# A change to a kernel

A Trainium2 kernel in raw Bass. Each change is traced through the code before it is run; then its result is given, and at the end why.

## The inputs

From the reference program:

~~~python
D_MODEL = 1024
BATCH = 1
SEQ = 512
DEPTH = 2
ROPE_THETA = 10000.0
QBLOCK = 128
NORM_EPS = 1e-6
NEG_INF = -1e30
MLA_HEADS = 8
MLA_Q_LORA = 384
MLA_KV_LORA = 256
MLA_NOPE = 64
MLA_ROPE = 32
MLA_V = 64
SWA_HEADS = 8
SWA_KV_HEADS = 2
SWA_HD = 64
SWA_WINDOW = 128
DIFF_HEADS = 4
DIFF_HD = 64
FOX_HEADS = 8
FOX_HD = 64
FORGET_BIAS_MEAN = 3.0
EVEN_WIDTH = MLA_HEADS * MLA_V + SWA_HEADS * SWA_HD
ODD_WIDTH = DIFF_HEADS * 2 * DIFF_HD + FOX_HEADS * FOX_HD
EVEN_SPLITS = [MLA_Q_LORA, MLA_KV_LORA, MLA_ROPE, SWA_HEADS * SWA_HD,
               SWA_KV_HEADS * SWA_HD, SWA_KV_HEADS * SWA_HD, EVEN_WIDTH]
ODD_SPLITS = [DIFF_HEADS * 2 * DIFF_HD, DIFF_HEADS * 2 * DIFF_HD, DIFF_HEADS * 2 * DIFF_HD,
              FOX_HEADS * FOX_HD, FOX_HEADS * FOX_HD, FOX_HEADS * FOX_HD, FOX_HEADS, ODD_WIDTH]
EVEN_IN = sum(EVEN_SPLITS)
ODD_IN = sum(ODD_SPLITS)
N_MIXERS = 2
CONV_WIDTH = 31
HGRN_HEADS = 8
HGRN_DK = D_MODEL // HGRN_HEADS
CHUNK = 64
D_FF = 4 * D_MODEL
def setup_inputs(seed=0):
    out = dict(first_inputs(seed))
    for name, value in second_inputs(seed + 1).items():
        if name != "x":
            out[name + "_2"] = value
    return out
def setup_inputs(seed=0):
    import zlib
    import numpy as np
    out = dict(_drawn_inputs(seed))
    spreads = {}
    factors = {'b_ada': 2.865,
     'g_pre': 4.902,
     'g_post': 6.233,
     'ev_q_norm': 8.0,
     'ev_kv_norm': 8.0,
     'ev_sinks': 8.0,
     'od_subln': 34.402,
     'norm1_g_2': 4.009,
     'ada_b_2': 2.728,
     'conv_dw_b_2': 21.962,
     'conv_ln_g_2': 5.139,
     'conv_ln_b_2': 43.147,
     'hgrn_lb_logits_2': 8.0,
     'hgrn_gn_g_2': 6.204,
     'norm2_g_2': 4.842}
    for name, (base, spread) in spreads.items():
        noise = np.random.default_rng([zlib.crc32(name.encode()), seed]).standard_normal(out[name].shape)
        drawn = base * np.exp(spread * noise) if base else spread * noise
        out[name] = __import__('jax').numpy.asarray(drawn.astype(out[name].dtype))
    for name, factor in factors.items():
        out[name] = (out[name] * factor).astype(out[name].dtype)
    return out
~~~

## The kernel

This version passes the check below. Parts that the changes do not touch are left out, as marked.

~~~python
import numpy as np
import concourse.bass as bass
from concourse import mybir
from contextlib import ExitStack
F32, F32R, BF16, U8 = mybir.dt.float32, mybir.dt.float32r, mybir.dt.bfloat16, mybir.dt.uint8
ALU, ACT, AX = mybir.AluOpType, mybir.ActivationFunctionType, mybir.AxisListType
P, S, D = 128, 512, 1024
C = D // P
NT = S // P
RING = 4
AHEAD = RING - 1
ADA_RING = 2
# ... lines 13 to 20 left out
    at, where = 0, {}
# ... lines 22 to 36 left out
        at, n = TABLES[name]
# ... lines 38 to 78 left out
        at, n = VECTORS[name]
# ... lines 80 to 99 left out
    ev, od, hg, ci = I["ev_w_in"][0], I["od_w_in"][0], I["hgrn_w_in_2"][0], I["conv_w_in_2"][0]
# ... lines 101 to 137 left out
class Signal:
    def __init__(self, sem):
        self.sem, self.total = sem, 0
    def take(self, n):
        m = Mark(self.sem, self.total)
        self.total += n
        return m
class Mark:
    def __init__(self, sem, base):
        self.sem, self.base = sem, base
    def at(self, k, less=0):
        return k + (self.base - less)
def build(nc, x_in, vec_in, tab_in, mask_in, w_in, ada_in, out, upto=99):
    ctx = ExitStack()
    with ctx:
        sems = {}
        free_places = {"evacuated_act": RING, "evacuated_dve": RING, "a_split": 2, "glu": 2}
        def signal(name):
            if name not in sems:
                sems[name] = Signal(ctx.enter_context(nc.semaphore(name)))
                sems[name].total = free_places.get(name, 0)
            return sems[name]
        def sb(name, shape, dt=F32):
            return ctx.enter_context(nc.sbuf_tensor(name, shape, dt))
        XT = sb("xT", [P, C, S])
        HH, HL = sb("h_hi", [P, C, S], F32R), sb("h_lo", [P, C, S], F32R)
        RAW = sb("w_raw", [P, RING, D])
        WH, WL = sb("w_hi", [P, RING, D], F32R), sb("w_lo", [P, RING, D], F32R)
        ADA = sb("ada_raw", [P, ADA_RING, D])
        VEC, TAB = sb("vectors", [P, NV]), sb("tables", [P, NTAB])
        MASKS = sb("level_masks", [P, 2, len(LEVELS), P], U8)
        MOD = sb("mod", [P, 24 + 24 + 48 + 48])
        COND = sb("cond", [P, 16])
        GAIN = sb("gains", [P, 64])
        BM = sb("masks_bf16", [P, 3, P], BF16)
        STAT = sb("stats", [P, 128])
# ... lines 174 to 177 left out
        def view(kb, shape, size=None):
            n = int(np.prod(shape))
            a = AR[:, int(kb * 256):int(kb * 256) + n]
            if len(shape) == 1:
                return a
            names = "abcd"[:len(shape)]
            return a.rearrange(f"p ({' '.join(names)}) -> p {' '.join(names)}", **{names[i]: shape[i] for i in range(len(shape))})
        bank = [ctx.enter_context(nc.psum_tensor(f"bank{i}", [P, S], F32)) for i in range(8)]
        proj_bank = bank[0:4]
        def vec(name, i=0, n=1):
            at, _ = VECTORS[name]
            return VEC[:, at + i:at + i + n]
# ... lines 190 to 199 left out
        w_lo_ready = ctx.enter_context(nc.semaphore("w_lo_ready"))
        tile_done = ctx.enter_context(nc.semaphore("tile_done"))
        ada_used = ctx.enter_context(nc.semaphore("ada_used"))
        out_sent = ctx.enter_context(nc.semaphore("out_sent"))
        class Own:
            def __init__(self, name):
                self.sem, self.n = ctx.enter_context(nc.semaphore(name)), 0
# ... lines 207 to 210 left out
        def split_hi(eng, slot, turn, n):
            eng.wait_ge(arrived[slot], 16 * turn + 16)
            eng.wait_ge(tile_done, n + 1)
            nc.scalar.activation(WH[:, slot, :], RAW[:, slot, :], ACT.Copy).then_inc(w_hi_ready, 1)
        def split_lo(eng, slot, n):
            eng.wait_ge(w_hi_ready, n + 1)
            nc.vector.tensor_tensor(WL[:, slot, :], RAW[:, slot, :], WH[:, slot, :].bitcast(F32), ALU.subtract).then_inc(w_lo_ready, 1)
# ... lines 218 to 229 left out
        class Project:
            def __init__(self, count, K, M, hi, lo, ready, evac, evac_engine="act", unrolled=False, rows=P, dve_work=None):
                self.n0, self.count, self.K, self.M, self.hi, self.lo = next_tile[0], count, K, M, hi, lo
                next_tile[0] += count
                self.dve_work = dve_work
                self.ready, self.evac, self.who, self.unrolled, self.rows = ready, evac, evac_engine, unrolled, rows
                self.free = signal("evacuated_" + evac_engine).take(count)
# ... lines 237 to 243 left out
            def pe(self, pe):
                for m, k in self.ready:
                    pe.wait_ge(m.sem, m.at(k))
                def body(n, t, slot, turn, j, half):
                    pe.wait_ge(w_lo_ready, n + 1 + RING)
                    pe.wait_ge(self.free.sem, self.free.at(t, less=RING - 1))
                    o = proj_bank[slot][0:self.M, :]
                    for k in range(self.K):
                        cols = slice(k * self.M, (k + 1) * self.M)
                        nc.tensor.matmul(o, WH[:, slot, cols], self.hi[:, k, :], start=(k == 0), stop=False)
                        nc.tensor.matmul(o, WH[:, slot, cols], self.lo[:, k, :], start=False, stop=False)
                        last = nc.tensor.matmul(o, WL[:, slot, cols], self.hi[:, k, :], start=False, stop=(k == self.K - 1))
                    last.then_inc(tile_done, 1)
                self.loop(pe, body)
            def act(self, act):
                def body(n, t, slot, turn, j, half):
                    ahead = (slot + AHEAD) % RING
                    if not isinstance(n, int) or n + AHEAD < N_TILES:
                        split_hi(act, ahead, turn + (1 if slot + AHEAD >= RING else 0), n + AHEAD)
                    if self.who == "act":
                        act.wait_ge(tile_done, n + 1 + RING)
                        self.evac(act, proj_bank[slot], t, j, half, self.free)
                self.loop(act, body)
            def dve(self, dve):
                def body(n, t, slot, turn, j, half):
                    if not isinstance(n, int) or n + AHEAD < N_TILES:
                        split_lo(dve, (slot + AHEAD) % RING, n + AHEAD)
                    if self.who == "dve":
                        dve.wait_ge(tile_done, n + 1 + RING)
                        self.evac(dve, proj_bank[slot], t, j, half, self.free)
# ... lines 274 to 279 stand in the diff
            return evac
        class Stage:
            def pe(self, e): pass
            def act(self, e): pass
            def dve(self, e): pass
        class FirstAda(Stage):
            def __init__(self):
                self.done, self.read = signal("ada_done").take(1), signal("mod_ready").take(1)
            def pe(self, pe):
                for t in range(ADA_FIRST):
                    if t % 4 == 0:
                        pe.wait_ge(first_ada[t // 4], 16)
                    for k in range(C):
                        last = nc.tensor.matmul(bank[5][:, t:t + 1], first_tiles[:, t, k * P:(k + 1) * P], COND[:, k:k + 1],
                                                start=(k == 0), stop=(k == C - 1))
                last.then_inc(self.done.sem, 1)
            def dve(self, dve):
                dve.wait_ge(self.done.sem, self.done.at(1))
                nc.vector.tensor_tensor(MOD[:, 0:ADA_FIRST], bank[5][:, 0:ADA_FIRST], vec("b_ada0", 0, ADA_FIRST), ALU.add).then_inc(self.read.sem, 1)
                dve.wait_ge(self.read.sem, self.read.at(1))
        first_tiles = view(0, (ADA_FIRST, D))
        def ada_tile(pe, a, column):
# ... lines 302 to 304 left out
            for k in range(C):
                last = nc.tensor.matmul(bank[3][:, column:column + 1], ADA[:, place % ADA_RING, k * P:(k + 1) * P], COND[:, cond + k:cond + k + 1],
                                        start=(k == 0), stop=(k == C - 1))
            last.then_inc(ada_used, 1)
        NS = 16
        def norm_scratch(kb):
            return view(kb, (2, S)), view(kb + 4, (2, S)), view(kb + 8, (2, S)), view(kb + 12, (S,)), view(kb + 14, (S,))
        class Norm(Stage):
            def __init__(self, src, n, gain, bias, hi, lo, at, scratch_kb=NS, ready=(), out=None, add=None, func=None, layer=False):
                self.src, self.n, self.gain, self.bias, self.hi, self.lo, self.at = src, n, gain, bias, hi, lo, at
                self.sq, self.t, self.h, self.rstd, self.mean = norm_scratch(scratch_kb)
                self.ready, self.out, self.addto, self.func, self.layer = ready, out, add, func, layer
                self.sq_ready, self.sq_used = signal("sq_ready").take(n), signal("sq_used").take(n + (n if layer else 0))
                self.std, self.t_ready = signal("std_ready").take(1), signal("normed").take(n)
                self.h_ready, self.split = signal("gained").take(0 if out else n), signal("h_split").take(0 if out else n)
                self.mean_ready = signal("mean_ready").take(1 if layer else 0)
                self.center = signal("centered").take(n if layer else 0)
            def pe(self, pe):
                for m, k in self.ready:
                    pe.wait_ge(m.sem, m.at(k))
                if self.layer:
                    for k in range(self.n):
                        last = nc.tensor.matmul(bank[6][:], ones, self.src[:, k, :], start=(k == 0), stop=(k == self.n - 1))
                        last.then_inc(self.sq_used.sem, 1)
# ... lines 329 to 395 left out
        def run(s):
            stages.append(s)
            return s
        class Do(Stage):
            def __init__(self, pe=None, act=None, dve=None):
                self._pe, self._act, self._dve = pe, act, dve
            def pe(self, e):
                if self._pe: self._pe(e)
            def act(self, e):
                if self._act: self._act(e)
            def dve(self, e):
                if self._dve: self._dve(e)
# ... lines 408 to 426 left out
        class Tokens(Stage):
            def __init__(self, items, ready=()):
                self.items, self.ready = items, ready
                self.done, self.copied = signal("v_transposed").take(len(items)), signal("v_copied").take(len(items))
            def pe(self, pe):
# ... lines 432 to 435 left out
                for i, (src, p0, w, dst) in enumerate(self.items):
# ... lines 437 to 439 left out
                    for t in range(NT):
                        last = nc.tensor.transpose(b[:, t * w:(t + 1) * w], src[:, t * P:(t + 1) * P], tab("ident", slice(p0, p0 + w), p0, w))
                    last.then_inc(self.done.sem, 1)
            def act(self, act):
                for i, (src, p0, w, dst) in enumerate(self.items):
                    act.wait_ge(self.done.sem, self.done.at(i + 1))
                    nc.scalar.activation(dst, bank[6 + i % 2][:, 0:NT * w].rearrange("p (t w) -> p t w", w=w), ACT.Copy).then_inc(self.copied.sem, 1)
        class Rope(Stage):
            def __init__(self, items, perm, cos, sin, t1, t2, ready=()):
                self.items, self.perm, self.cos, self.sin, self.t1, self.t2, self.ready = items, perm, cos, sin, t1, t2, ready
                self.rotated, self.roped = signal("rotated").take(len(items)), signal("roped").take(len(items))
# ... lines 451 to 458 left out
            def dve(self, dve):
                for m, k in self.ready:
                    dve.wait_ge(m.sem, m.at(k))
                for i, (z, rows) in enumerate(self.items):
                    dve_done(nc.vector.tensor_tensor(self.t1[rows, :], z, tab(self.cos, rows), ALU.mult))
                    dve.wait_ge(self.rotated.sem, self.rotated.at(i + 1))
                    dve_done(nc.vector.tensor_tensor(self.t2[rows, :], bank[4 + i % 2][rows, :], tab(self.sin, rows), ALU.mult))
                    dve.wait_ge(dve_done.sem, dve_done.n)
                    nc.vector.tensor_tensor(z, self.t1[rows, :], self.t2[rows, :], ALU.add).then_inc(self.roped.sem, 1)
                    dve.wait_ge(self.roped.sem, self.roped.at(i + 1))
        class Attention(Stage):
            def __init__(self, heads, scale, finish, e, pt, ready=(), window=False, sink=None, forget=None, lam=None, dv=64, ada=0):
                self.heads, self.scale, self.finish, self.E, self.PT = heads, scale, finish, e, pt
                self.ready, self.window, self.sink, self.forget, self.lam, self.dv = ready, window, sink, forget, lam, dv
                self.units = [(h, i) for h in range(len(heads)) for i in range(NT)]
                self.maps = len(heads[0][0])
                rows = len(self.units) * self.maps
                self.ada, self.rows, self.mod_ready = ada, rows, signal("mod_ready").take(1)
                self.per_out = 2 if dv == 64 else 1
                self.scored, self.max_ready = signal("scored").take(rows), signal("max_ready").take(rows)
                self.exp_ready, self.p_ready = signal("exp_ready").take(rows), signal("p_ready").take(len(self.units))
                self.turned, self.pt_ready = signal("turned").take(len(self.units)), signal("pt_ready").take(len(self.units))
                self.out_done = signal("out_done").take(len(self.units))
                self.out_read = signal("out_read").take(len(heads) // self.per_out)
            def keys(self, i):
                return range(i - 1 if self.window and i else 0, i + 1) if self.window else range(i + 1)
            def pe(self, pe):
# ... lines 486 to 489 left out
                for u in range(U + 2):
# ... lines 491 to 508 left out
                    if 1 <= u <= U:
# ... lines 510 to 515 left out
                        for a in range(n):
                            last = nc.tensor.transpose(bank[6][:, a * P:(a + 1) * P], self.E[:, (v * self.maps) % 4, a * P:(a + 1) * P], ident)
                        last.then_inc(self.turned.sem, 1)
                    if u >= 2:
# ... lines 520 to 527 left out
                        for a, j in enumerate(js):
                            last = nc.tensor.matmul(bank[7][p0:p0 + self.dv, i * P:(i + 1) * P], self.heads[h][1](j), self.PT[:, v % 2, a * P:(a + 1) * P],
                                                    start=(a == 0), stop=(a == len(js) - 1))
                        last.then_inc(self.out_done.sem, 1)
            def act(self, act):
                U = len(self.units)
                for u in range(U + 1):
                    if u < U:
                        h, i = self.units[u]
                        w = P * len(self.keys(i))
                        for m in range(self.maps):
# ... lines 539 to 542 left out
                            ins = nc.scalar.activation(self.E[:, r % 4, 0:w], bank[4 + r % 2][:, 0:w], ACT.Exp, bias=STAT[:, 8 + r % 4:9 + r % 4],
                                                       scale=self.scale, accum_out=STAT[:, 16 + r % 4:17 + r % 4])
# ... lines 545 to 558 left out
            def dve(self, dve):
# ... lines 560 to 567 left out
                for u in range(U + 3):
# ... lines 569 to 585 left out
                    if 1 <= u <= U:
# ... lines 587 to 589 left out
                        for m in range(self.maps):
# ... lines 591 to 598 left out
                            if m == 1:
                                dve_done(nc.vector.tensor_tensor(ri, ri, self.lam, ALU.mult))
                                dve.wait_ge(dve_done.sem, dve_done.n)
                                E1, E2 = self.E[:, (r - 1) % 4, 0:w], self.E[:, r % 4, 0:w]
# ... lines 603 to 628 left out
            def dve(d):
                nc.vector.tensor_tensor(GAIN[:, 8:16], MOD[:, 24 * l + 16:24 * l + 24], vec("g_post", 8 * l, 8), ALU.mult).then_inc(ready.sem, 1)
                d.wait_ge(ready.sem, ready.at(1))
            run(Do(None, None, dve))
        def mod_gain(l):
            at = 24 * l
            ready = signal("gains").take(1)
            def dve(d):
                nc.vector.scalar_tensor_tensor(GAIN[:, 0:8], MOD[:, at + 8:at + 16], 1.0, vec("g_pre", 8 * l, 8), ALU.add, ALU.mult).then_inc(ready.sem, 1)
                d.wait_ge(ready.sem, ready.at(1))
            def act(a):
                a.wait_ge(ready.sem, ready.at(1))
            run(Do(None, act, dve))
        def even_layer():
            run(FirstAda())
            mod_gain(0)
            n1 = run(Norm(XT, C, lambda k: GAIN[:, k:k + 1], lambda k: MOD[:, k:k + 1], HH, HL, 0))
            G, Q, KV, Z = view(0, (8, S)), view(16, (8, S)), view(32, (8, S)), view(48, (12, S))
            VM, VS = view(72, (NT, 8, 64)), view(80, (NT, P))
# ... lines 648 to 655 left out
            items = [(KV[64:128, h, :], 64, 64, VM[:, :, h, :]) for h in range(8)] + [(Z[:, 11, :], 0, P, VS)]
            tv = run(Tokens(items, ready=[(pk.free, 8)]))
# ... lines 658 to 675 left out
                                gated_finish(4, G, tmp, None), E, PT, ready=[(mla.out_read, 4)], window=True, sink=True, ada=48))
            gate_gain(0)
            Y = view(32, (8, S))
            yp = run(Project(8, C, P, HH, HL, [(swa.out_read, 4)], plain_evac(Y, 0)))
            np0 = run(Norm(Y, C, lambda k: GAIN[:, 8 + k:9 + k], None, None, None, 0, ready=[(yp.free, 8)],
                           out=lambda k: XT[:, k, :], add=lambda k: XT[:, k, :]))
# ... lines 682 to 691 stand in the diff
                for i in range(len(self.items)):
                    pe.wait_ge(self.squared.sem, self.squared.at(i + 1))
                    if i >= 2:
                        pe.wait_ge(self.rooted.sem, self.rooted.at(i - 1))
                    nc.tensor.matmul(bank[4 + i % 2][:], ones, self.sq[:, i % 2, :], start=True, stop=True).then_inc(self.summed.sem, 1)
            def act(self, act):
                for m, k in self.ready:
                    act.wait_ge(m.sem, m.at(k))
                for i, (src, gain, gate) in enumerate(self.items):
                    if i >= 2:
                        act.wait_ge(self.summed.sem, self.summed.at(i - 1))
                    nc.scalar.activation(self.sq[:, i % 2, :], src, ACT.Square).then_inc(self.squared.sem, 1)
                    act.wait_ge(self.summed.sem, self.summed.at(i + 1))
                    if i >= 2:
                        act.wait_ge(self.split.sem, self.split.at(i - 1))
                    nc.scalar.activation(self.r[:, i % 2, :], bank[4 + i % 2][:], ACT.Sqrt, bias=vec("eps"), scale=1.0 / P).then_inc(self.rooted.sem, 1)
            def dve(self, dve):
                for m, k in self.ready:
                    dve.wait_ge(m.sem, m.at(k))
                for i, (src, gain, gate) in enumerate(self.items):
                    dve.wait_ge(self.rooted.sem, self.rooted.at(i + 1))
                    r = self.r[:, i % 2, :]
                    dve_done(nc.vector.reciprocal(r, r))
# ... lines 715 to 726 stand in the diff
            mod_gain(1)
            n1 = run(Norm(XT, C, lambda k: GAIN[:, k:k + 1], lambda k: MOD[:, 24 + k:25 + k], HH, HL, 0, ready=[xready]))
            G, Z = view(0, (8, S)), view(16, (25, S))
            a1 = run(Project(25, C, P, HH, HL, [(n1.split, C)], plain_evac(Z, 0)))
            a2 = run(Project(8, C, P, HH, HL, [], plain_evac(G, 0, ACT.Silu)))
            DVT, FVT = view(66, (NT, 4 * P)), view(74, (NT, 4 * P))
            tv = run(Tokens([(Z[:, 17 + i, :], 0, P, (DVT if i < 4 else FVT)[:, :, (i % 4) * P:(i % 4 + 1) * P]) for i in range(8)], ready=[(a2.free, 8)]))
# ... lines 734 to 756 left out
            def forget_act(a):
# ... lines 758 to 760 left out
                nc.scalar.activation(NF, NF, ACT.Ln, bias=ones[0:8, 0:1], scale=1.0).then_inc(fa.sem, 1)
                a.wait_ge(fg.sem, fg.at(6))
                nc.scalar.activation(STAT[:, 42:44], STAT[:, 40:42], ACT.Exp).then_inc(fa.sem, 1)
# ... lines 764 to 775 left out
            hn = run(HeadNorm([(Z[:, h, :], vec("subln"), G[:, h, :]) for h in range(4)], HH, HL, 0, 50, 1.0 - lam_init, ready=[(fox.out_read, 4)]))
# ... lines 777 to 784 left out
            def dve(d):
                nc.vector.scalar_tensor_tensor(GAIN[:, 16:24], MOD[:, at + 8:at + 16], 1.0, vec("norm1", 8 * l, 8), ALU.add, ALU.mult).then_inc(ready.sem, 1)
                nc.vector.scalar_tensor_tensor(GAIN[:, 24:32], MOD[:, at + 32:at + 40], 1.0, vec("norm2", 8 * l, 8), ALU.add, ALU.mult).then_inc(ready.sem, 1)
                d.wait_ge(ready.sem, ready.at(2))
            run(Do(None, lambda a: a.wait_ge(ready.sem, ready.at(2)), dve))
        def residual(gate_at):
            def evac(eng, b, t, j, half, free):
                x = XT[:, bass.ds(t, 1), :].rearrange("p a s -> p (a s)")
                g = MOD[:, bass.ds(t + gate_at, 1)]
                nc.vector.scalar_tensor_tensor(x, b[:], g, x, ALU.mult, ALU.add).then_inc(free.sem, 1)
            return evac
        def mlp(l, xr):
# ... lines 797 to 800 left out
            for g in range(4):
                squared, a_hi, a_split = signal("a_squared").take(8), signal("a_hi").take(8), signal("a_split").take(8)
                relued = signal("relued").take(8)
                def evac(eng, b, t, j, half, free, squared=squared, a_split=a_split, relued=relued):
                    eng.wait_ge(a_split.sem, a_split.at(t, less=1))
                    nc.scalar.activation(R2[:, j % 2, :], b[:], ACT.Relu).then_inc(free.sem, 1)
                    eng.wait_ge(free.sem, free.at(t, less=-1))
                    nc.scalar.activation(A2[:, j % 2, :], R2[:, j % 2, :], ACT.Square).then_inc(squared.sem, 1)
                def work(eng, t, j, half, squared=squared, a_hi=a_hi, a_split=a_split):
                    eng.wait_ge(squared.sem, squared.at(t, less=-1))
                    nc.vector.tensor_copy(AH[:, bass.ds(t, 1), :].rearrange("p a s -> p (a s)"), A2[:, j % 2, :]).then_inc(a_hi.sem, 1)
                    eng.wait_ge(a_hi.sem, a_hi.at(t, less=-1))
                    nc.vector.tensor_tensor(AL[:, bass.ds(t, 1), :].rearrange("p a s -> p (a s)"), A2[:, j % 2, :],
                                            AH[:, bass.ds(t, 1), :].rearrange("p a s -> p (a s)").bitcast(F32), ALU.subtract).then_inc(a_split.sem, 1)
# ... lines 815 to 819 left out
        AH = nc.alloc_sbuf_tensor_at("a_hi_t", [P, 8, S], F32R, offset=arena_offset + 48 * 1024)
        AL = nc.alloc_sbuf_tensor_at("a_lo_t", [P, 8, S], F32R, offset=arena_offset + 64 * 1024)
        def conv_layer(xready):
            mod_gain2(0)
            n1 = run(Norm(XT, C, lambda k: GAIN[:, 16 + k:17 + k], lambda k: MOD[:, 48 + k:49 + k], HH, HL, 0, ready=[xready]))
# ... lines 825 to 827 left out
            def pad(d):
                nc.vector.memset(U[:, :, 0:PAD], 0.0).then_inc(padded.sem, 1)
                nc.vector.memset(U[:, :, PAD + S:W], 0.0).then_inc(padded.sem, 1)
# ... lines 831 to 833 left out
            def conv_evac(eng, b, t, j, half, free):
                if j % 2 == 0:
                    c = bass.ds(half, 1)
                    nc.scalar.activation(U[:, c, PAD:PAD + S].rearrange("p a s -> p (a s)"), b[:], ACT.Copy).then_inc(free.sem, 1)
                else:
                    eng.wait_ge(glu.sem, glu.at(half, less=1))
                    nc.scalar.activation(SG[:, j // 2, :], b[:], ACT.Sigmoid).then_inc(free.sem, 1)
            def conv_work(eng, t, j, half):
# ... lines 842 to 844 left out
                eng.wait_ge(pc.free.sem, pc.free.at(t, less=-1))
                u = U[:, bass.ds(c, 1), :].rearrange("p a s -> p (a s)")
                y = Y[:, bass.ds(c, 1), :].rearrange("p a s -> p (a s)")
                nc.vector.tensor_tensor(u[:, PAD:PAD + S], u[:, PAD:PAD + S], SG[:, j // 2, :], ALU.mult).then_inc(glu.sem, 1)
                eng.wait_ge(glu.sem, glu.at(c, less=-1))
                at, _ = VECTORS["dw_w"]
                bat, _ = VECTORS["dw_b"]
                nc.vector.tensor_scalar(y, u[:, 0:S], VEC[:, bass.ds(c * TAPS + at, 1)], VEC[:, bass.ds(c + bat, 1)], ALU.mult, ALU.add).then_inc(taps.sem, 1)
                for tap in range(1, TAPS):
                    eng.wait_ge(taps.sem, taps.at(c * TAPS, less=-tap))
                    nc.vector.scalar_tensor_tensor(y, u[:, tap:tap + S], VEC[:, bass.ds(c * TAPS + (at + tap), 1)], y, ALU.mult, ALU.add).then_inc(taps.sem, 1)
                eng.wait_ge(taps.sem, taps.at(c * TAPS, less=-TAPS))
            pc = Project(16, C, P, HH, HL, [(n1.split, C)], conv_evac, dve_work=conv_work)
            run(pc)
            ln = run(Norm(Y, C, lambda k: vec("ln_g", k), lambda k: vec("ln_b", k), HH, HL, 0, scratch_kb=0, ready=[(taps, 8 * TAPS)], func=ACT.Silu, layer=True))
# ... lines 860 to 867 stand in the diff
                self.kmul = signal("k_scaled").take(2)
                self.dx, self.ex = signal("decay_ready").take(16), signal("decay_exp").take(18)
                self.x_ready, self.scored, self.picked = signal("level_ready").take(18), signal("level_scored").take(20), signal("level_picked").take(16)
                self.ax, self.pv = signal("cross_ready").take(4), signal("pv_done").take(2)
                self.summed = signal("o_copied").take(1)
                self.o_ready = signal("o_ready").take(1)
            @staticmethod
            def order(d, r):
                return r if d == 0 else NT - 1 - r
            def pe(self, pe):
                for m, k in self.after:
                    pe.wait_ge(m.sem, m.at(k))
                for d in range(2):
                    tl = lambda r: slice(self.order(d, r) * P, self.order(d, r) * P + P)
                    for ev in range(10):
                        pe.wait_ge(self.x_ready.sem, self.x_ready.at(9 * d + min(ev, 8) + 1))
                        b = bank[4 + ev % 2]
                        if ev >= 2:
                            pe.wait_ge(self.picked.sem, self.picked.at(8 * d + ev - 1))
                        elif d:
                            pe.wait_ge(self.ax.sem, self.ax.at(2))
                        if ev < 8:
                            for j in range(NT):
                                c = slice(j * P, (j + 1) * P)
                                lhs = self.K[:, d, c] if ev == 0 else self.X[:, (ev - 1) % 2, c]
                                rhs = self.Q[:, c] if ev == 0 else self.X[:, (ev - 1) % 2, c]
                                last = nc.tensor.matmul(b[:, c], lhs, rhs, start=True, stop=True)
                        elif ev == 8:
                            last = nc.tensor.matmul(b[:, 0:3 * P], self.KE[:, tl(0)], self.QS[:, 0:3 * P], start=True, stop=True)
                        else:
# ... lines 898 to 903 stand in the diff
                        o = bank[7 - d][:, tl(r)]
                        pairs = [(self.order(d, r), self.A[:, tl(r)])]
                        for q in range(r):
                            at = (0, 3, 5)[q] + r - q - 1
                            pairs.append((self.order(d, q), self.AX[:, at * P:(at + 1) * P]))
                        for i, (src, a) in enumerate(pairs):
                            last = nc.tensor.matmul(o, self.VT[:, src, :], a, start=(i == 0), stop=(i == len(pairs) - 1))
                    last.then_inc(self.pv.sem, 1)
            def act(self, act):
                for d in range(2):
                    act.wait_ge(self.mixed.sem, self.mixed.at(d + 1))
                    nc.scalar.activation(self.B[:, d, :], self.B[:, d, :], ACT.Ln).then_inc(self.logged.sem, 1)
# ... lines 916 to 921 stand in the diff
                        nc.scalar.activation(v[:, :, m:2 * m], v[:, :, m:2 * m], ACT.Exp, scale=-sign).then_inc(self.ex.sem, 1)
                    if d:
                        act.wait_ge(self.scored.sem, self.scored.at(10))
                    B3 = self.B[:, d, :].rearrange("p (b c) -> p b c", c=P)
                    edge = P - 1 if d == 0 else 0
                    nc.scalar.activation(self.ET, B3[:, :, edge], ACT.Exp)
                    nc.scalar.activation(self.E2, self.B[:, d, :], ACT.Exp).then_inc(self.ex.sem, 1)
                    act.wait_ge(self.dx.sem, self.dx.at(8 * d + 8))
                    nc.scalar.activation(self.KE, self.KE, ACT.Exp, scale=-1.0).then_inc(self.ex.sem, 1)
                    if d:
# ... lines 932 to 937 stand in the diff
            def dve(self, dve):
                lb, om = GAIN[:, 32 + self.h:33 + self.h], GAIN[:, 40 + self.h:41 + self.h]
                for m, k in self.after:
                    dve.wait_ge(m.sem, m.at(k))
                for d in range(2):
                    b = self.B[:, d, :]
                    dve_done(nc.vector.tensor_scalar(b, b, om, lb, ALU.mult, ALU.add))
                    nc.vector.tensor_scalar(self.K[:, d, :], self.K[:, d, :], om, None, ALU.mult).then_inc(self.kmul.sem, 1)
                    dve.wait_ge(dve_done.sem, dve_done.n)
                    nc.vector.tensor_scalar(b, b, 2.0 ** -63, None, ALU.max).then_inc(self.mixed.sem, 1)
                for d in range(2):
                    B = self.B[:, d, :]
                    dve.wait_ge(self.logged.sem, self.logged.at(d + 1))
                    dve.wait_ge(self.kmul.sem, self.kmul.at(d + 1))
                    for j in range(NT):
                        tile = B[:, j * P:(j + 1) * P]
                        tile = tile if d == 0 else tile[:, ::-1]
                        last = dve_done(nc.vector.tensor_tensor_scan(tile, ones, tile, 0.0, ALU.mult, ALU.add))
                    dve.wait_ge(dve_done.sem, dve_done.n)
                    def sub(l):
                        if l >= 2 or d:
                            dve.wait_ge(self.x_ready.sem, self.x_ready.at(9 * d + (l if l >= 2 else 0)))
                        if l < len(LEVELS):
                            m = LEVELS[l]
                            v = self.DX[:, l % 2, :].rearrange("p (b c) -> p b c", c=2 * m)
                            src = B.rearrange("p (b c) -> p b c", c=2 * m)
                            at = m - 1 if d == 0 else m
                        else:
                            m = P // 2
                            v = self.KE.rearrange("p (b c) -> p b c", c=P)
                            src = B.rearrange("p (b c) -> p b c", c=P)
# ... lines 969 to 971 left out
                        nc.vector.tensor_tensor(v, src, src[:, :, at:at + 1].to_broadcast([P, S // (2 * m), 2 * m]), ALU.subtract).then_inc(self.dx.sem, 1)
                    def pick(ev):
                        dve.wait_ge(self.scored.sem, self.scored.at(10 * d + ev + 1))
                        A3 = self.A.rearrange("p (b c) -> p b c", c=P)
                        b3 = bank[4 + ev % 2][:].rearrange("p (b c) -> p b c", c=P)
                        if ev == 0:
                            if d:
                                dve.wait_ge(self.pv.sem, self.pv.at(1))
                            nc.vector.tensor_tensor(A3, b3, ident.unsqueeze(1).to_broadcast([P, NT, P]), ALU.mult).then_inc(self.picked.sem, 1)
                        else:
                            dve.wait_ge(self.picked.sem, self.picked.at(8 * d + ev))
                            nc.vector.copy_predicated(A3, MASKS[:, d, ev - 1, :].unsqueeze(1).to_broadcast([P, NT, P]), b3).then_inc(self.picked.sem, 1)
                    sub(0)
# ... lines 985 to 990 stand in the diff
                        x = self.X[:, l % 2, :].rearrange("p (b c) -> p b c", c=2 * m)
                        left, right = (self.K[:, d, :], self.Q) if d == 0 else (self.Q, self.K[:, d, :])
                        left, right = (y.rearrange("p (b c) -> p b c", c=2 * m) for y in (left, right))
                        nc.vector.tensor_tensor(x[:, :, 0:m], e[:, :, 0:m], left[:, :, 0:m], ALU.mult)
                        nc.vector.tensor_tensor(x[:, :, m:2 * m], e[:, :, m:2 * m], right[:, :, m:2 * m], ALU.mult).then_inc(self.x_ready.sem, 1)
                        pick(l)
                    pick(len(LEVELS))
                    dve.wait_ge(self.ex.sem, self.ex.at(9 * d + 9))
                    QS3 = self.QS.rearrange("p (b c) -> p b c", c=P)
                    q3, e3 = (y.rearrange("p (b c) -> p b c", c=P) for y in (self.Q, self.E2))
                    o = slice(1, 4) if d == 0 else slice(2, None, -1)
                    dve_done(nc.vector.tensor_tensor(self.KE, self.KE, self.K[:, d, :], ALU.mult))
                    dve_done(nc.vector.tensor_tensor(QS3[:, 0:3, :], q3[:, o, :], e3[:, o, :], ALU.mult))
                    dve.wait_ge(dve_done.sem, dve_done.n)
                    dve_done(nc.vector.tensor_copy(QS3[:, 3:5, :], QS3[:, 1:3, :]))
                    dve_done(nc.vector.tensor_copy(QS3[:, 5, :], QS3[:, 2, :]))
                    dve.wait_ge(dve_done.sem, dve_done.n)
                    e1, e2 = (self.ET[:, self.order(d, r):self.order(d, r) + 1] for r in (1, 2))
                    dve_done(nc.vector.tensor_scalar(QS3[:, 1:3, :], QS3[:, 1:3, :], e1, None, ALU.mult))
# ... lines 1010 to 1015 stand in the diff
        def lower_bounds():
            s1, s2 = signal("lb_steps"), signal("lb_exp").take(1)
            s1 = s1.take(9)
            a, b, c = STAT[:, 64:72], STAT[:, 72:80], STAT[:, 80:88]
            l0, l1 = vec("lb", 0, 8), vec("lb", 8, 8)
            def dve(d):
# ... lines 1022 to 1035 left out
                step(nc.vector.tensor_tensor(GAIN[:, 32:40], c, a, ALU.subtract))
                step(nc.vector.tensor_scalar(GAIN[:, 40:48], GAIN[:, 32:40], -1.0, 1.0, ALU.mult, ALU.add))
            def act(e):
                e.wait_ge(s1.sem, s1.at(3))
                nc.scalar.activation(STAT[:, 64:80], STAT[:, 64:80], ACT.Exp).then_inc(s2.sem, 1)
            run(Do(None, act, dve))
        def hgrn(xr):
# ... lines 1043 to 1055 stand in the diff
                    elif t <= 2:
# ... lines 1057 to 1072 stand in the diff
        if upto >= 3:
            final = xready = conv_layer(xready)
        if upto >= 4:
            final = xready = mlp(0, xready)
        if upto >= 5:
            final = xready = hgrn(xready)
        if upto >= 6:
# ... lines 1080 to 1087 left out
        def _(sp):
            def weights(first, end):
                def load(n, slot):
                    sp.wait_ge(w_lo_ready, n + 1)
                    sp.dma_start(RAW[:, slot, :], w_in[bass.ds(n, 1), :, :].rearrange("a p m -> p (a m)")).then_inc(arrived[slot], 16)
# ... lines 1093 to 1108 left out
            sp.dma_start(view(64, (2 * len(LEVELS) * P,)), mask_in).then_inc(inputs_in, 16)
# ... lines 1110 to 1136 left out
def kernel(**inputs):
    import concourse.bacc as _bacc
    from concourse.bass_utils import run_bass_kernel_spmd as _run
    I = {k: np.ascontiguousarray(v) for k, v in inputs.items()}
# ... lines 1141 to 1155 left out
~~~

## The check

Each version is built for the chip and then run in the instruction-level simulator with its race detector on. The run must end, and the outputs must be finite and agree with the reference within bounds. A version can fail by a data race, a semaphore race, a deadlock, NaN or inf, wrong values, a read of memory that it has not written, or a refusal by the build. The simulator fills memory that was never written with NaN and refuses most reads of bytes that still belong to an earlier tile.

## Change 1, to the kernel above

~~~diff
--- before.py
+++ after.py
@@ -274,6 +274,28 @@
                     if self.dve_work:
                         self.dve_work(dve, t, j, half)
                 self.loop(dve, body)
+        class Interleaved(Project):
+            def pe_part(self, pe, t, part):
+                n = self.n0 + t
+                slot = n % RING
+                if part == 0:
+                    pe.wait_ge(w_lo_ready, n + 1 + RING)
+                    pe.wait_ge(self.free.sem, self.free.at(t, less=RING - 1))
+                for k in range(part * self.K // 2, (part + 1) * self.K // 2):
+                    cols, o = slice(k * P, (k + 1) * P), proj_bank[slot][:]
+                    nc.tensor.matmul(o, WH[:, slot, cols], self.hi[:, k, :], start=(k == 0), stop=False)
+                    nc.tensor.matmul(o, WH[:, slot, cols], self.lo[:, k, :], start=False, stop=False)
+                    last = nc.tensor.matmul(o, WL[:, slot, cols], self.hi[:, k, :], start=False, stop=(k == self.K - 1))
+                if part == 1:
+                    last.then_inc(tile_done, 1)
+            def act_part(self, act, t):
+                n = self.n0 + t
+                act.wait_ge(tile_done, n + 1 + RING)
+                self.evac(act, proj_bank[n % RING], t, t % RING, t // 2, self.free)
+                split_hi(act, (n + AHEAD) % RING, (n + AHEAD) // RING, n + AHEAD)
+            def dve_part(self, dve, t):
+                n = self.n0 + t
+                split_lo(dve, (n + AHEAD) % RING, n + AHEAD)
         def plain_evac(dst, at, func=ACT.Copy, rows=slice(0, P)):
             def evac(eng, b, t, j, half, free):
                 nc.scalar.activation(dst[rows, bass.ds(t + at, 1), :].rearrange("p a s -> p (a s)"), b[rows, :], func).then_inc(free.sem, 1)
@@ -682,10 +704,12 @@
             return (np0.t_ready, C)
         xready = even_layer()
         class HeadNorm(Stage):
-            def __init__(self, items, hi, lo, at, scratch_kb, scale=1.0, ready=()):
+            def __init__(self, items, hi, lo, at, scratch_kb, scale=1.0, ready=(), plain=None):
+                self.plain = plain
                 self.items, self.hi, self.lo, self.at, self.scale, self.ready = items, hi, lo, at, scale, ready
                 n = len(items)
-                self.sq, self.r, self.t = view(scratch_kb, (2, S)), view(scratch_kb + 4, (2, S)), view(scratch_kb + 8, (S,))
+                self.t = view(scratch_kb, (S,))
+                self.sq, self.r = view(scratch_kb + 2, (min(n, 2), S)), view(scratch_kb + 2 + 2 * min(n, 2), (min(n, 2), S))
                 self.squared, self.summed = signal("head_squared").take(n), signal("head_summed").take(n)
                 self.rooted, self.split = signal("head_rooted").take(n), signal("head_split").take(n)
             def pe(self, pe):
@@ -715,12 +739,28 @@
                     dve.wait_ge(dve_done.sem, dve_done.n)
                     dve_done(nc.vector.scalar_tensor_tensor(self.t, src, gain, r, ALU.mult, ALU.mult))
                     dve.wait_ge(dve_done.sem, dve_done.n)
+                    if self.plain is not None:
+                        nc.vector.tensor_tensor(self.plain, self.t, gate, ALU.mult).then_inc(self.split.sem, 1)
+                        continue
                     dve_done(nc.vector.scalar_tensor_tensor(self.t, self.t, self.scale, gate, ALU.mult, ALU.mult))
                     dve.wait_ge(dve_done.sem, dve_done.n)
                     dve_done(nc.vector.tensor_copy(self.hi[:, self.at + i, :], self.t))
                     dve.wait_ge(dve_done.sem, dve_done.n)
                     nc.vector.tensor_tensor(self.lo[:, self.at + i, :], self.t, self.hi[:, self.at + i, :].bitcast(F32), ALU.subtract).then_inc(self.split.sem, 1)
                 dve.wait_ge(self.split.sem, self.split.at(len(self.items)))
+        class Split(Stage):
+            def __init__(self, src, n, hi, lo, ready):
+                self.src, self.n, self.hi, self.lo, self.ready = src, n, hi, lo, ready
+                self.high, self.split = signal("o_hi").take(n), signal("o_split").take(n)
+            def act(self, act):
+                for m, k in self.ready:
+                    act.wait_ge(m.sem, m.at(k))
+                for k in range(self.n):
+                    nc.scalar.activation(self.hi[:, k, :], self.src[:, k, :], ACT.Copy).then_inc(self.high.sem, 1)
+            def dve(self, dve):
+                for k in range(self.n):
+                    dve.wait_ge(self.high.sem, self.high.at(k + 1))
+                    nc.vector.tensor_tensor(self.lo[:, k, :], self.src[:, k, :], self.hi[:, k, :].bitcast(F32), ALU.subtract).then_inc(self.split.sem, 1)
         final, final_src = xready, XT[:]
         lam_init = 0.8 - 0.6 * float(np.exp(-0.3))
         def odd_layer(xready):
@@ -860,8 +900,8 @@
             pr = run(Project(8, C, P, HH, HL, [(ln.split, C)], residual(48 + 16), evac_engine="dve"))
             return (pr.free, 8)
         class HgrnHead(Stage):
-            def __init__(self, h, buf, after):
-                self.h, self.after = h, after
+            def __init__(self, h, buf, after, weave=None):
+                self.h, self.after, self.weave = h, after, weave
                 self.Q, self.K, self.B, self.VT, self.A, self.AX = buf["Q"], buf["K"], buf["B"], buf["VT"], buf["A"], buf["AX"]
                 self.DX, self.X, self.QS, self.KE, self.E2, self.OS, self.ET = (buf[k] for k in ("DX", "X", "QS", "KE", "E2", "OS", "ET"))
                 self.mixed, self.logged = signal("gate_mixed").take(2), signal("gate_logged").take(2)
@@ -898,6 +938,9 @@
                             nc.tensor.matmul(b[:, 0:2 * P], self.KE[:, tl(1)], self.QS[:, 3 * P:5 * P], start=True, stop=True)
                             last = nc.tensor.matmul(b[:, 2 * P:3 * P], self.KE[:, tl(2)], self.QS[:, 5 * P:6 * P], start=True, stop=True)
                         last.then_inc(self.scored.sem, 1)
+                        g = 10 * d + ev
+                        if self.weave and g % 2:
+                            self.weave.pe_part(pe, g // 4, g % 4 // 2)
                     pe.wait_ge(self.picked.sem, self.picked.at(8 * d + 8))
                     pe.wait_ge(self.ax.sem, self.ax.at(2 * d + 2))
                     for r in range(NT):
@@ -916,6 +959,9 @@
                 for d in range(2):
                     sign = -1.0 if d == 0 else 1.0
                     for l, m in enumerate(LEVELS):
+                        g = 10 * d + l + 1
+                        if self.weave and (g + 3) % 4 == 0 and g >= 5:
+                            self.weave.act_part(act, (g - 5) // 4)
                         act.wait_ge(self.dx.sem, self.dx.at(8 * d + l + 1))
                         v = self.DX[:, l % 2, :].rearrange("p (b c) -> p b c", c=2 * m)
                         nc.scalar.activation(v[:, :, 0:m], v[:, :, 0:m], ACT.Exp, scale=sign)
@@ -932,6 +978,10 @@
                         act.wait_ge(self.pv.sem, self.pv.at(1))
                     for i in range(2):
                         act.wait_ge(self.scored.sem, self.scored.at(10 * d + 9 + i))
+                        if self.weave and (d, i) == (0, 1):
+                            self.weave.act_part(act, 1)
+                        if self.weave and (d, i) == (1, 1):
+                            self.weave.act_part(act, 4)
                         nc.scalar.activation(self.AX[:, 3 * P * i:3 * P * (i + 1)], bank[4 + i][:, 0:3 * P], ACT.Copy).then_inc(self.ax.sem, 1)
                 act.wait_ge(self.pv.sem, self.pv.at(1))
                 nc.scalar.activation(self.OS, bank[7][:], ACT.Copy).then_inc(self.summed.sem, 1)
@@ -985,6 +1035,9 @@
                     dve_done(nc.vector.tensor_copy(STAT[:, 60:61], vec("zero")))
                     nc.vector.tensor_copy(STAT[:, 61:62], vec("zero")).then_inc(self.x_ready.sem, 1)
                     for l, m in enumerate(LEVELS):
+                        g = 10 * d + l + 1
+                        if self.weave and (g + 3) % 4 == 0 and g >= 5:
+                            self.weave.dve_part(dve, (g - 5) // 4)
                         sub(l + 1)
                         dve.wait_ge(self.ex.sem, self.ex.at(9 * d + l + 1))
                         e = self.DX[:, l % 2, :].rearrange("p (b c) -> p b c", c=2 * m)
@@ -1010,6 +1063,8 @@
                     dve_done(nc.vector.tensor_scalar(QS3[:, 4, :], QS3[:, 4, :], e2, None, ALU.mult))
                     dve.wait_ge(dve_done.sem, dve_done.n)
                     nc.vector.tensor_scalar(QS3[:, 2, :], QS3[:, 2, :], e2, None, ALU.mult).then_inc(self.x_ready.sem, 1)
+                    if self.weave:
+                        self.weave.dve_part(dve, 4 if d else 1)
                 dve.wait_ge(self.summed.sem, self.summed.at(1))
                 dve.wait_ge(self.pv.sem, self.pv.at(2))
                 nc.vector.tensor_tensor(self.OS, self.OS, bank[6][:], ALU.add).then_inc(self.o_ready.sem, 1)
@@ -1043,13 +1098,13 @@
             mod_gain2(1)
             lower_bounds()
             n1 = run(Norm(XT, C, lambda k: GAIN[:, 16 + k:17 + k], lambda k: MOD[:, 96 + k:97 + k], HH, HL, 0, ready=[xr]))
-            buf = dict(Q=view(0, (S,)), K=view(2, (2, S)), B=view(6, (2, S)), A=view(14, (S,)), DX=view(16, (2, S)), X=view(20, (2, S)),
-                       QS=view(24, (6 * P,)), KE=view(27, (S,)), E2=view(29, (S,)), AX=view(31, (6 * P,)), VT=view(34, (NT, P)),
-                       OS=view(36, (S,)), ET=STAT[:, 90:94])
-            VF, GF = view(10, (S,)), view(12, (S,))
-            last = (n1.split, C)
-            for h in range(8):
-                both = signal("gates_read").take(0)
+            shared = dict(A=view(28, (S,)), DX=view(30, (2, S)), X=view(34, (2, S)), QS=view(38, (6 * P,)), KE=view(41, (S,)),
+                          E2=view(43, (S,)), AX=view(45, (6 * P,)), VT=view(48, (NT, P)), OS=view(50, (S,)), ET=STAT[:, 90:94])
+            OH = view(60, (8, S))
+            def head_buffers(h):
+                at = 14 * (h % 2)
+                return dict(shared, Q=view(at, (S,)), K=view(at + 2, (2, S)), B=view(at + 6, (2, S)), VF=view(at + 10, (S,)), GF=view(at + 12, (S,)))
+            def head_evac(buf):
                 def evac(eng, b, t, j, half, free):
                     if t == 0:
                         nc.scalar.activation(buf["Q"], b[:], ACT.Silu).then_inc(free.sem, 1)
@@ -1057,16 +1112,22 @@
                         nc.scalar.activation(buf["B"][:, t - 1, :], b[:], ACT.Sigmoid)
                         nc.scalar.activation(buf["K"][:, t - 1, :], b[:], ACT.Sigmoid, scale=-1.0).then_inc(free.sem, 1)
                     elif t == 3:
-                        nc.scalar.activation(VF, b[:], ACT.Copy).then_inc(free.sem, 1)
+                        nc.scalar.activation(buf["VF"], b[:], ACT.Copy).then_inc(free.sem, 1)
                     else:
-                        nc.scalar.activation(GF, b[:], ACT.Silu).then_inc(free.sem, 1)
-                run(Do(None, (lambda e, last=last: e.wait_ge(last[0].sem, last[0].at(last[1])))))
-                pj = run(Project(5, C, P, HH, HL, [last], evac, unrolled=True))
-                tv = run(Tokens([(VF, 0, P, buf["VT"])], ready=[(pj.free, 5)]))
-                hh = run(HgrnHead(h, buf, [(tv.copied, 1)]))
-                hn = run(HeadNorm([(buf["OS"], vec("gn", h), GF)], AH, AL, h, 38, ready=[(hh.o_ready, 1)]))
+                        nc.scalar.activation(buf["GF"], b[:], ACT.Silu).then_inc(free.sem, 1)
+                return evac
+            pj = run(Project(5, C, P, HH, HL, [(n1.split, C)], head_evac(head_buffers(0)), unrolled=True))
+            for h in range(8):
+                buf = head_buffers(h)
+                tv = run(Tokens([(buf["VF"], 0, P, buf["VT"])], ready=[(pj.free, 5)]))
+                nxt = Interleaved(5, C, P, HH, HL, [], head_evac(head_buffers(h + 1))) if h < 7 else None
+                hh = run(HgrnHead(h, buf, [(tv.copied, 1)], weave=nxt))
+                pj = nxt
+                hn = run(HeadNorm([(buf["OS"], vec("gn", h), buf["GF"])], None, None, h, 52, ready=[(hh.o_ready, 1)], plain=OH[:, h, :]))
                 last = (hn.split, 1)
-            pr = run(Project(8, C, P, AH, AL, [last], residual(96 + 16), evac_engine="dve"))
+            so = run(Split(OH, C, HH, HL, ready=[last]))
+            last = (so.split, C)
+            pr = run(Project(8, C, P, HH, HL, [last], residual(96 + 16), evac_engine="dve"))
             return (pr.free, 8)
         if upto >= 2:
             final = xready = odd_layer(xready)
~~~

### Trace

1. The hunks, in order.
- `Interleaved(Project)`: part-wise PE, ACT and DVE work on proj banks 0-3, WH/WL/RAW, `tile_done`, `w_hi_ready`, `w_lo_ready`, `evacuated_act`.
- `HeadNorm.__init__`: `plain`; scratch now t, then sq and r sized by `min(n, 2)`.
- `HeadNorm.dve`: plain branch writes `self.plain` and increments `head_split`.
- `Split`: ACT writes hi, DVE writes lo; `o_hi`, `o_split`.
- `HgrnHead`: `weave` argument, hooks in pe, act (three places) and dve (two places).
- `hgrn`: new arena map, two parities of Q/K/B/VF/GF, OH at 60 KiB, removed `Do` wait, projection of head h+1 woven into head h, final `Split` into HH/HL.

2. PE tile enumeration. `g = 10 * d + ev`, and odd g calls `pe_part(g // 4, g % 4 // 2)`. g=1 gives (0,0), g=3 (0,1), g=5 (1,0), g=7 (1,1), g=9 (2,0), 11 (2,1), 13 (3,0), 15 (3,1), 17 (4,0), 19 (4,1). With K=8 the halves are k 0..3 and 4..7, start at k=0, stop at k=7. Tile 2 stays open over the PV matmuls of d=0, which go to bank 7. The Trainium skill says that a first matmul's flag clears only its own bank, so the open sum in banks 0-3 survives.

3. ACT and DVE enumeration. Seven levels follow from the eight picks. For d=0, g runs 1..7 and only g=5 (l=4) qualifies: part 0. Then (0,1) on ACT and the end of d=0 on DVE give part 1. For d=1, g runs 11..17: g=13 (l=2) gives part 2, g=17 (l=6) part 3. The tail gives part 4. Both engines see 0,1,2,3,4, once each.

4. Could part 0 deadlock? ACT at l=4 waits for tile 0, posted after PE ev=3. That ev needs `x_ready` at 4, posted by DVE after l=2, and `picked` at 2, posted after l=1 at the latest. DVE stops at its l=4 for `w_hi_ready`, having already posted these. ACT needs only dx 1..4 to reach l=4, and DVE has issued sub(0..4). The chain runs forward.

5. Part 1: ACT waits `scored` 10, then tile 1, finished after g=7. DVE posts `x_ready` 9 before its `dve_part(1)`, so ev=8 and ev=9 can run. Part 2: ACT at d=1, l=2 needs PE ev=1, which needs `x_ready` 11 (after DVE l=0) and `ax` 2, posted earlier. Part 3: ACT at l=6 needs ev=5, with `x_ready` 15 after l=4; `picked` 12 precedes DVE's l=6. Part 4: ACT has `scored` 20, and PE's g=19 half follows without a wait. DVE has posted everything by then. No cycle appears.

6. Weight ring. PE tile t needs `w_lo_ready` for n0+t. Tiles n0..n0+2 were split by the preceding project, whose last body splits its n+3. Tile 3 is split in part 0, before g=13; tile 4 in part 1, before g=17. Tile 4's bank needs tile 0 evacuated: `free.at(4, less=3)` is base+1, met by part 0. Part 4 splits n0+7, the next project's third tile, the place where both a woven and a plain project expect to begin. `split_hi` for n+3 waits for tile n-1, so WH is free. DVE's WL write waits for that ACT's `w_hi_ready`, so it inherits the wait. Turn `(n + AHEAD) // RING` equals the old carry rule. Construction order still gives 5 tiles per head, then 8.

7. Arena map in KiB: parity 0 is 0-14, parity 1 is 14-28, A 28-30, DX 30-34, X 34-38, QS 38-41, KE 41-43, E2 43-45, AX 45-48, VT 48-50, OS 50-52, t 52-54, sq 54-56, r 56-58, OH 60-76. Nothing overlaps. AL already reaches 80, so OH is inside the arena. Norm scratch 16-32 is finished before the first project, whose PE waits `n1.split`; ACT reaches its evacuation through `tile_done`.

8. Can ACT in head h overwrite a parity still read for head h-1? Q, K and B readers on DVE precede `o_ready`, which ACT awaits in HeadNorm. PE's reads precede `scored`. GF is read later, by DVE in HeadNorm(h-1), where the plain product precedes the `split` wait and every `dx` increment of head h; ACT awaits dx before part 0. VF's PE reader is covered by `v_transposed`. The removed `Do` wait thus has replacements.

9. Who writes each head's inputs? For h=0 the plain Project; for h+1 `head_evac(head_buffers(h + 1))` in all five parts. Tokens waits for `(pj.free, 5)`, where `pj` is the woven object, and HgrnHead waits for `tv.copied`, a later ACT instruction than every evacuation. The sigmoid B write without an increment precedes an increment on the same queue; the Trainium skill gives ACT a strict FIFO queue.

10. PSUM without a Project between heads. Tokens writes bank 6 next, last read by DVE's OS addition. PE in HeadNorm waits `squared`, posted after ACT saw `o_ready`: ordered. HeadNorm's bank 4 is read by ACT's Sqrt; next head's ev=0 waits for `x_ready`, which DVE posts after waiting `rooted`. Bank 7's ACT read is awaited through `summed` and `o_ready`. Woven tiles use banks 0-3 only.

11. Shared buffers across heads: VT is rewritten by ACT after `o_ready`, which implies `pv` 2. OS is rewritten by ACT after dx waits that follow HeadNorm's DVE reads. sq is reused after `summed`, r after the same dx chain. A and X are rewritten by DVE after it waited `pv` 2.

12. HeadNorm for the odd layer uses 50-52 for t, 52-56 sq, 56-60 r: the same 50-60 total as before, and both ACT and DVE wait for `fox.out_read`. The plain branch waits `dve_done` after writing t, and ends in the `split` wait. Its omitted factor is 1.0 for these heads, so values agree.

13. Split. ACT awaits `hn.split`, so OH is complete, since all heads' writes are earlier DVE work. HH is still read by woven matmuls until head 6's last tile, whose `tile_done` ACT awaited in part 4. DVE writes HL after `o_hi`. PE's final project awaits `o_split` at 8, implying HH too. hi is F32R from a Copy and lo is its residue, as with AH/AL. Later, AH (48-64) and AL (64-80) overlap OH, but their DVE writer has already awaited all ACT reads of OH through `o_hi`, and its own reads through `tile_done`, behind PE's wait for `o_split` at 8.

14. No certain or possible fault was found. The riskiest access is ACT's evacuation into the opposite parity while HeadNorm's GF read has only DVE-side completion. It is closed by `dve.wait_ge(self.split.sem, ...)` ahead of DVE's `dx` increments and ACT's `act.wait_ge(self.dx.sem, ...)`. Project.loop and part of Tokens.pe are left out, but their contracts are unchanged in the diff. The forecast is a pass.

Verdict before the run: it passes the check (chance of passing: 88 in 100).

### Result

The version passed the check.

## Why change 1 passed

A near version deadlocked:

~~~text
DeadlockException: Deadlock detected!
simulate(): machine quiescent with 14 timeline(s) still parked — deadlock:
  Core 0: DVE waits for ACT, ACT waits for PE, PE waits for DVE.
  The program has branches, so an instruction said to be still to come may never run.
  Core 0: DVE is stuck at I-16828 (TensorTensor, kernel.py:217): w_hi_ready (Sem111) is 185 and must be >= 186. ACT I-11405 (Activation, kernel.py:214) would add 1, but comes 5 instructions after I-11399, where ACT is stuck; 67 more instructions
~~~

From that version to this one:

~~~diff
--- before.py
+++ after.py
@@ -1049,6 +1049,4 @@
                         pick(l)
                     pick(len(LEVELS))
-                    if self.weave and d:
-                        self.weave.dve_part(dve, 4)
                     dve.wait_ge(self.ex.sem, self.ex.at(9 * d + 9))
                     QS3 = self.QS.rearrange("p (b c) -> p b c", c=P)
@@ -1066,4 +1064,6 @@
                     dve.wait_ge(dve_done.sem, dve_done.n)
                     nc.vector.tensor_scalar(QS3[:, 2, :], QS3[:, 2, :], e2, None, ALU.mult).then_inc(self.x_ready.sem, 1)
+                    if self.weave:
+                        self.weave.dve_part(dve, 4 if d else 1)
                 dve.wait_ge(self.summed.sem, self.summed.at(1))
                 dve.wait_ge(self.pv.sem, self.pv.at(2))
~~~

The tightest place is the last woven split of each head. `dve_part(dve, 4)` blocks DVE in `eng.wait_ge(w_hi_ready, n + 1)`. ACT posts that increment in `act_part(act, 4)`, after it waits for `scored` 19 and 20 of the head. PE posts those at ev 8 and 9, after `self.x_ready.at(9 * d + min(ev, 8) + 1)`, which is 18. DVE's 18th increment is on the final `QS3[:, 2, :]` scaling. This version calls `dve_part` after that line, so PE can score, ACT can evacuate and split, and DVE is released. At d=0 the same order holds, with 9 and 10.

The near version called part 4 straight after `pick(len(LEVELS))`, before the `KE` and `QS3` work. DVE then waited for a split that needed its own later increment. The message fits: DVE at the `split_lo` TensorTensor, `w_hi_ready` 185 against 186, DVE on ACT, ACT on PE, PE on DVE. It does not name the semaphores where ACT and PE stood. They are likely `scored` 19 and `x_ready` 18.

By the shown diff the near version also had no `dve_part(dve, 1)`, so tile 4's `WL` slot was never split under that call. Its separate effect is not run. The deciding rule, that an in-order DVE stream cannot post past its own wait, comes from the code, and the message agrees.

On a chip. No chip run of this version is shown, and a pass in the simulator leaves that open.

The trace in hindsight. The forecast was right. Step 5 decided it: `x_ready` 9 comes before `dve_part(1)`, and for part 4 "DVE has posted everything by then". Step 5 leaves the second count unwritten; it is 10 after `sub(0)`, 17 after seven levels, 18 after the `QS3` scaling. Recounts agree: `x_ready` 4, 11 and 15, `picked` 2 and 12, tiles 3 and 4 split by parts 0 and 1, and the 28 to 58 KiB map with OH at 60 to 76. Step 14 picked the GF read as riskiest, whereas the near run shows the part 4 order was. Step 14 takes `Project.loop` and part of `Tokens.pe` on unseen lines. The pass settles the deadlock and race doubts for the simulator only.

To carry over. When a producer-consumer step is woven into another stage's in-order engine streams, check at each insertion that the engine has already posted every increment the other engines need to reach the increment it now waits for. Also check that each part index is called exactly once per engine.
